# A change to a kernel

A Trainium2 kernel in Tile. Each change is traced through the code before it is run; then its result is given, and at the end why.

## The inputs

From the reference program:

~~~python
D_MODEL = 2048
BATCH = 1
SEQ = 1024
DEPTH = 1
DEC_BATCH = 8
DEC_SEQ = 16
PAST_LEN = 1024
CHUNK = 64
Q_BLOCK = 128
HEAD_DIM = 128
SB_HEADS = 8
RET_HEADS = 8
SB_WIDTH = SB_HEADS * HEAD_DIM
RET_WIDTH = RET_HEADS * HEAD_DIM
MIX_WIDTH = SB_WIDTH + RET_WIDTH
IN_WIDTH = 4 * SB_WIDTH + 4 * RET_WIDTH
ROPE_BASE = 10000.0
EPS = 1e-6
kernel_name = "sandwich_hymba_stickbreak_retention_step"
_drawn_inputs = setup_inputs
def setup_inputs(seed: int = 0) -> dict:
    key = jax.random.key(seed)
    ks = jax.random.split(key, 11)
    f32 = jnp.float32
    nrm = jax.random.normal
    return {
        "x_prompt": nrm(ks[0], (BATCH, SEQ, D_MODEL), f32),
        "x_sample": nrm(ks[1], (DEC_BATCH, DEC_SEQ, D_MODEL), f32),
        "cache_sb_k": nrm(ks[2], (DEPTH, DEC_BATCH, PAST_LEN, SB_HEADS, HEAD_DIM), f32),
        "cache_sb_v": nrm(ks[3], (DEPTH, DEC_BATCH, PAST_LEN, SB_HEADS, HEAD_DIM), f32),
        "state_ret": nrm(ks[4], (DEPTH, DEC_BATCH, RET_HEADS, HEAD_DIM, HEAD_DIM), f32),
        "norm_pre": 1.0 + 0.05 * nrm(ks[5], (DEPTH, D_MODEL), f32),
        "w_in": nrm(ks[6], (DEPTH, D_MODEL, IN_WIDTH), f32) * (D_MODEL ** -0.5),
        "sb_head_norm": 1.0 + 0.05 * nrm(ks[7], (DEPTH, SB_WIDTH), f32),
        "ret_head_norm": 1.0 + 0.05 * nrm(ks[8], (DEPTH, RET_WIDTH), f32),
        "w_out": nrm(ks[9], (DEPTH, MIX_WIDTH, D_MODEL), f32) * (MIX_WIDTH ** -0.5),
        "norm_post": 1.0 + 0.05 * nrm(ks[10], (DEPTH, D_MODEL), f32),
    }
def setup_inputs(seed=0):
    import zlib
    import numpy as np
    out = dict(_drawn_inputs(seed))
    spreads = {}
    factors = {}
    for name, (base, spread) in spreads.items():
        noise = np.random.default_rng([zlib.crc32(name.encode()), seed]).standard_normal(out[name].shape)
        drawn = base * np.exp(spread * noise) if base else spread * noise
        out[name] = __import__('jax').numpy.asarray(drawn.astype(out[name].dtype))
    for name, factor in factors.items():
        out[name] = (out[name] * factor).astype(out[name].dtype)
    return out
~~~

## The kernel

This version passes the check below. Parts that the changes do not touch are left out, as marked.

~~~python
import math
from contextlib import ExitStack, nullcontext
import concourse.bass as bass
import concourse.tile as tile
from concourse import mybir
from concourse._compat import with_exitstack
from concourse.masks import make_identity
F32 = mybir.dt.float32
F32R = mybir.dt.float32r
AF = mybir.ActivationFunctionType
ALU = mybir.AluOpType
PSUM = bass.MemoryType.PSUM
DRAM = bass.MemoryType.DRAM
P = 128
D = 2048
KT = D // P
H = 8
NB = 8
DS = 16
PAST = 1024
PT = 8
NT = PT + 1
SAMPLE = PT
WQ = 4
# ... lines 25 to 27 left out
PRE_CUT = 8
PRE_G = 2
D_REST = 8
# ... lines 31 to 34 left out
L_STEP = (46, 46)
# ... lines 36 to 39 left out
D_DTO = 34
D_DTI = 30
D_DTR = 8
V_BUFS = 6
D_RET = (7, 6)
D_RO = (32, 30)
# ... lines 46 to 58 stand in the diff
@with_exitstack
def tile_hybrid_step(
    ctx: ExitStack,
    tc: tile.TileContext,
    x_prompt,
    x_sample,
# ... lines 65 to 85 left out
):
    nc = tc.nc
    GROUPS = (
        dict(tiles=(0, 1, 2, 3, SAMPLE), pieces=((0, 256), (256, 384))),
        dict(tiles=(4, 5, 6, 7), pieces=((0, 512),)),
    )
# ... lines 92 to 96 left out
    NMAX = GROUPS[0]["n"]
    xs_flat = x_sample.rearrange("b t d -> (b t) d")
    ys_flat = y_sample.rearrange("b t d -> (b t) d")
    def x_rows(t):
        return x_prompt[0, t * P : (t + 1) * P, :] if t < PT else xs_flat
    def y_rows(t):
        return y_prompt[0, t * P : (t + 1) * P, :] if t < PT else ys_flat
    const = ctx.enter_context(tc.tile_pool(name="const", bufs=1))
    scr = ctx.enter_context(tc.tile_pool(name="scr", bufs=1, space=DRAM))
    mp = ctx.enter_context(tc.tile_pool(name="mp", bufs=1))
    wp = ctx.enter_context(tc.tile_pool(name="wp", bufs=4))
    accp = ctx.enter_context(tc.tile_pool(name="accp", bufs=2, space=PSUM))
    ident = const.tile([P, P], F32, name="ident")
    make_identity(nc, ident)
    eps = const.tile([P, 1], F32, name="eps")
    nc.vector.memset(eps, EPS)
    dec = const.tile([P, H, 8], F32, name="dec")
    gains = const.tile([P, 2, H], F32, name="gains")
    NB_TOK = GROUPS[1]["n"]
    s_h = scr.tile([P, KT, NB_TOK], F32, name="s_h")
# ... lines 117 to 127 stand in the diff
    def inv_rms(pool, ssq, n, name):
        shape = list(ssq.shape)
        v = pool.tile(shape, F32, name=f"{name}v")
        r = pool.tile(shape, F32, name=f"{name}r")
        u = pool.tile(shape, F32, name=f"{name}u")
        nc.vector.tensor_scalar(v, ssq, 1.0 / n, EPS, ALU.mult, ALU.add)
        nc.scalar.activation(r, v, AF.Sqrt)
        nc.vector.reciprocal(r, r)
        nc.vector.tensor_tensor(u, r, r, ALU.mult)
        nc.vector.tensor_tensor(u, u, v, ALU.mult)
        nc.vector.tensor_scalar(u, u, -0.5, 1.5, ALU.mult, ALU.add)
        nc.vector.tensor_tensor(r, r, u, ALU.mult)
        return r
# ... lines 141 to 143 left out
    product = [None]
    AFTER = mybir.DependencyInfo(mybir.DependencyClass.NoSync, mybir.DependencyReason.DATA)
    def place(inst):
        if product[0] is not None:
            tc.add_manual_dep(inst.ins, product[0].ins.name, AFTER, reason="placed behind a product")
    class Job:
        def __init__(self, steps, after=0):
            self.steps, self.at, self.done = steps, clock[0] + after, False
            jobs.append(self)
    def tick():
        clock[0] += 1
        for job in jobs:
            if job.at <= clock[0]:
                wait = next(job.steps, None)
                jobs.remove(job)
                if wait is None:
                    job.done = True
                else:
                    job.at = clock[0] + wait
                    jobs.append(job)
                return
    def drain(job):
        while job is not None and not job.done:
            tick()
    def moving_part(pool, n, q):
        return [pool.tile([P, WQ, n], F32R, name=f"m{s}{q}", tag=f"m{s}{q}") for s in "hl"]
    def moving(pool, n):
        return [list(x) for x in zip(*(moving_part(pool, n, q) for q in range(KT // WQ)))]
    def load_block(main, k, at, src):
        q, j = divmod(k, WQ)
        for o, m, ap in src(k):
            place(nc.sync.dma_start(main[1][q][:, j, at + o : at + o + m].bitcast(F32), ap))
    def cut_part(main, q, at, n):
        for j in range(0, WQ, 2):
            hi, lo = (x[q][:, j : j + 2, at : at + n] for x in main)
            place(nc.scalar.activation(hi, lo.bitcast(F32), AF.Copy))
            nc.vector.tensor_tensor(lo, lo.bitcast(F32), hi.bitcast(F32), ALU.subtract)
    FULL = "rq rk rv rg ret q k v sg", "rq rk rg ret q k sg"
    order = {
        0: [(step, h) for h in range(H) for step in FULL[h % 2].split()],
        1: [
# ... lines 185 to 192 stand in the diff
    TOGETHER = {(0, "k", 7): ("sg",), (1, "rq", 0): ("rk", "rg", "k"), (1, "rg", 7): ("sg",)}
    REFILL = {
# ... lines 195 to 201 stand in the diff
    def column_load(name, k0, k, col, width):
        def load():
            wr = wp.tile([P, k, width], F32, name=name, tag="wr")
            rows = slice(k0 * P, (k0 + k) * P)
            last_load[0] = nc.sync.dma_start(
                wr, w_in[0, rows, col : col + width].rearrange("(k p) e -> p k e", p=P)
            )
            return wr
        return load
    def both_load(k, lo):
        def load():
            wr = wp.tile([P, 2, 2 * P], F32, name="wrx", tag="wr")
            both = w_in[0, k * P : (k + 1) * P, :].rearrange("p (c e) -> p c e", c=2)
            last_load[0] = nc.sync.dma_start(wr, both[:, :, lo : lo + 2 * P])
            return wr
        return load
    def panel_load(k, lo, width):
        def load():
            wr = wp.tile([P, width], F32, name="wr3", tag="wr")
            last_load[0] = nc.sync.dma_start(wr, w_out[0, k * P : (k + 1) * P, lo : lo + width])
# ... lines 222 to 227 stand in the diff
        if step in ("v", "rv"):
            return [column_load("wrn", 2 * w, 2, at, 2 * P) for w in range(KT // 2)]
        return [column_load("wr", w * WQ, WQ, at, P) for w in range(KT // WQ)]
    last_load = [None]
    to_load = []
    for gi in range(2):
        skip = []
        for step, h in order[gi][1 - gi :]:
            if step == "ret" or (step, h) in skip:
                continue
            group = (step,) + TOGETHER.get((gi, step, h), ())
            skip += [(other, h) for other in group[1:]]
            loads = [projection_loads(other, h) for other in group]
            if len(group) == 1:
                to_load += loads[0]
# ... lines 243 to 252 stand in the diff
        for w in part:
            wr = first[w]() if first else take_w()
            wh = wp.tile([P, WQ, P], F32R, name="wh", tag="wh")
            wl = wp.tile([P, WQ, P], F32R, name="wl", tag="wl")
            split(wh, wl, wr)
            yield w, wh, wl
    def products(mov, acc, pieces, w, wh, wl):
        hi, lo = mov
        for j in range(WQ):
            for n, (lhs, rhs) in enumerate(((wh, hi), (wh, lo), (wl, hi))):
                for a, (o, m) in zip(acc, pieces):
                    last = nc.tensor.matmul(
# ... lines 265 to 273 left out
    def acc_banks(pieces):
        return [accp.tile([P, 512], F32, name=f"acc{i}", tag=f"acc{i}") for i in range(len(pieces))]
    def project(pieces, mov):
        acc = acc_banks(pieces)
        for w, wh, wl in load_w():
# ... lines 279 to 282 left out
        for half in range(2):
# ... lines 284 to 291 left out
    def replace_operand(n, load):
        main = [[], []]
        def begin(q):
            for x, y in zip(main, moving_part(mp, NMAX, q)):
                x.append(y)
            load(main, q)
        run.update(after=main, load=begin, split=lambda q: cut_part(main, q, 0, n))
    def project_rows(g, mov, dst, off):
        hi, lo = mov
        nt = len(g["tiles"])
        banks = [
            accp.tile([P, 2, 2 * P], F32, name=f"accn{b}", tag=f"acc{b % 2}") for b in range((nt + 1) // 2)
        ]
# ... lines 305 to 325 left out
        for b, bank in enumerate(banks):
# ... lines 327 to 331 left out
        hi, lo = mov
        banks = [accp.tile([P, 512], F32, name=f"accx{t}", tag=f"acc{1 - t // 2}") for t in range(4)]
# ... lines 334 to 347 left out
    with ExitStack() as s1:
        tp = s1.enter_context(tc.tile_pool(name="tp", bufs=1))
        ep = s1.enter_context(tc.tile_pool(name="ep", bufs=1))
        def evac_split(acc, hi, lo, off=0):
# ... lines 352 to 373 left out
        ends = {"d": None}
        pair = {}
# ... lines 376 to 386 left out
        mov = moving(mp, NMAX)
        g0 = GROUPS[0]
        with tc.tile_pool(name="p0", bufs=2) as p0, tc.tile_pool(name="p0s", bufs=1) as p0s, tc.tile_pool(
            name="p0p", bufs=4, space=PSUM
        ) as p0p:
# ... lines 392 to 398 left out
                ssq = p0.tile([P, 1], F32, name="ssq", tag="ssq")
# ... lines 400 to 411 left out
            tiles = g0["tiles"]
# ... lines 413 to 456 left out
            def stage_rest():
                for i, t in enumerate(GROUPS[1]["tiles"]):
                    hs = p0s.tile([P, KT, P], F32, name="hs", tag="hs")
# ... lines 460 to 470 left out
            job = Job(stage_rest(), D_REST)
            first = first_inputs(g0, mov, list(zip(acc, g0["pieces"])))
            drain(job)
        kq = s1.enter_context(tc.tile_pool(name="kq", bufs=1))
        zp = s1.enter_context(tc.tile_pool(name="zp", bufs=1))
        op = s1.enter_context(tc.tile_pool(name="op", bufs=2))
        late = s1.enter_context(ExitStack())
        ip = late.enter_context(tc.tile_pool(name="ip", bufs=1))
# ... lines 479 to 485 stand in the diff
        parf = par.rearrange("p a c j t -> p a (c j t)")
        def turn_out(src, tag, q=nc.gpsimd):
            m = src.shape[1] // 32
            s = scr.tile([m, P, 32], F32, name=tag)
            most = 28 if q is nc.gpsimd else m
            for lo in range(0, m, most):
# ... lines 492 to 497 left out
        def turn_in(s, raw, q=nc.sync):
# ... lines 499 to 537 left out
            def done(self, i):
                sq = op.tile([P, P], F32, name="sq", tag="sq", bufs=1)
                nc.scalar.activation(sq, self.o[:, i, :], AF.Square, accum_out=self.ssq[:, i : i + 1])
            def finish(self, b, h, gates, gate, dst):
                rs = inv_rms(op, self.ssq, P, "o")
                nc.vector.tensor_tensor(
                    self.o, self.o, rs.unsqueeze(2).to_broadcast([P, self.nt, P]), ALU.mult
                )
                flat = self.o.rearrange("p k d -> p (k d)")
                s = turn_out(flat, f"s_o{b}_{h}_{self.nt}")
                yield D_TO[phase[0]]
                turn_in(s, flat)
                yield D_TI[phase[0]]
                while gate not in gates:
                    yield 3
                gT = gates[gate]
                n = self.nt * P
                for k in range(self.nt):
                    c = slice(k * P, (k + 1) * P)
                    blk = op.tile([P, P], F32, name="oT", tag="oT", bufs=1)
                    untangle(blk, flat[:, c])
                    nc.vector.scalar_tensor_tensor(
                        gT[:, c], blk, gains[:, b, h : h + 1], gT[:, c], ALU.mult, ALU.mult
                    )
                nc.gpsimd.dma_start(dst, gT[:, :n])
# ... lines 563 to 635 left out
        def decode(h, qs, rest):
# ... lines 637 to 648 left out
            def load(m):
                s, j, c = chunk(m)
                kc = ip.tile([P, 512], F32, name="kc", tag="kc", bufs=4)
                for i in range(4):
                    (nc.gpsimd if i < 2 else nc.sync).dma_start(
                        kc[32 * i : 32 * i + 32, :].rearrange("p (k d) -> p k d", d=32),
                        cache_k[0, 2 * c + j, s * 512 : (s + 1) * 512, h, 32 * i : 32 * i + 32].rearrange(
                            "(k p) d -> p k d", p=32
                        ),
                    )
                return kc
# ... lines 660 to 719 left out
            for k in range(0, 8, 2):
# ... lines 721 to 725 left out
                done = None
                for kk in (k, k + 1):
                    vc = values[kk]
                    for c in range(4):
# ... lines 730 to 735 left out
                        done = done or mm
            out = Out(1, "os")
            od = out.o[:, 0, :]
            nc.vector.tensor_copy(od, po[:, 2 * P : 3 * P])
            for j in range(2):
                nc.vector.scalar_tensor_tensor(
# ... lines 742 to 748 stand in the diff
            def scores(i, kind):
                bs = slice(i * P, (i + 1) * P)
                ps = psz.tile([P, 512], F32, name="rs", tag="z")
                nc.tensor.matmul(ps[:, :P], rk[:, bs], rq[:, bs], start=True, stop=True)
                sc = op.tile([P, P], F32, name="sc", tag="sc")
                nc.vector.tensor_tensor(sc, ps[:, :P], dT[:, kind, :], ALU.mult)
# ... lines 755 to 765 left out
                elif SAMPLE in g["tiles"]:
# ... lines 767 to 795 left out
            if SAMPLE in g["tiles"]:
# ... lines 797 to 833 left out
        def ret_branch(gi, g, h, ret):
            rq, rk = ret["rq"], ret["rk"]
            nt = len(g["tiles"])
# ... lines 837 to 840 left out
            raw = out.o.rearrange("p k d -> p (k d)")
# ... lines 842 to 844 left out
            untangle(rkn[:, :n], raw)
            rkn = rkn.rearrange("p (k d) -> p k d", d=P)
            if SAMPLE in g["tiles"]:
                nc.vector.tensor_scalar(rkn[:, 5, :], rkn[:, 4, :], dec[:, h, 5:6], None, ALU.mult)
                nc.vector.tensor_scalar(rkn[:, 4, :], rkn[:, 4, :], dec[:, h, 4:5], None, ALU.mult)
            nc.vector.tensor_scalar(rkn[:, :4, :], rkn[:, :4, :], dec[:, h, 1:2], None, ALU.mult)
# ... lines 851 to 857 stand in the diff
            kn = ip.tile([P, n], F32, name="kn", tag="kn") if gi else ep.tile([P, n], F32, name="kn", tag="rkn")
            nc.vector.transpose(kn[:, : 4 * P], kT)
            if ks is not None:
                nc.vector.transpose(kn[:, 4 * P :], ks)
            for i in range(4):
                q, ds = slice(32 * i, 32 * i + 32), slice(32 * i, 32 * i + 32)
# ... lines 864 to 875 left out
            out = yield from stick_breaking(tiles, h, q2, keys, rest)
            vn = rest["vn"]
            nc.scalar.dma_start(
                v_prompt[0, 0, tiles[0] * P : (tiles[0] + 4) * P, h, :].rearrange("(t p) d -> p t d", p=P),
                vn[:, off : off + 4, :],
            )
# ... lines 882 to 888 stand in the diff
            def __init__(self, gi, h, last):
                self.gi, self.h, self.last = gi, h, last
                self.rest, self.ret = {}, {}
                self.sb_job = self.ret_job = self.sg_acc = self.q2 = self.k2 = None
                self.g = GROUPS[gi]
                self.tiles = self.g["tiles"][:4]
# ... lines 895 to 898 left out
            def drain_last(self, kind):
                if self.last:
                    drain(getattr(self.last, kind + "_job"))
                    drain({"sb": self.last.rest, "ret": self.last.ret}[kind]["end"])
            def do_rq(self):
                if (self.gi, "rq", self.h) in TOGETHER:
                    banks = [accp.tile([P, 512], F32, name="acc", tag=f"acc{i}") for i in (0, 0, 1, 1)]
                    done = self.end_rq, self.end_rk, self.end_rg, self.end_k
# ... lines 907 to 909 left out
            def end_rq(self, acc):
                if self.last:
                    drain(self.last.ret_job)
                self.ret["rq"] = rope(acc, "rq", *ropes)
            def do_rk(self):
                if "rk" not in self.ret:
                    self.end_rk(project(self.g["pieces"], mov))
            def end_rk(self, acc):
                self.ret["rk"] = rope(acc, "rk", *ropes)
            def do_rv(self):
                pair["r"] = ep.tile([P, 5, 2, P], F32, name="rv", tag="rv")
# ... lines 921 to 929 stand in the diff
                elif "rg" not in self.ret:
                    self.end_rg(project(self.g["pieces"], mov))
            def end_rg(self, acc):
                self.drain_last("ret")
                self.ret["rg"] = gate(acc, "rg")
# ... lines 935 to 938 left out
            def do_q(self):
                nonlocal ip
                acc = project(self.pieces, mov)
                while self.last and "scored" not in self.last.rest:
                    tick()
                if (self.gi, self.h) == (1, 0):
                    drain(self.last.sb_job)
# ... lines 946 to 951 stand in the diff
                    drain(run["dec"])
                    qs = kq.tile([P, P], F32, name="qs", tag="qs")
                    nc.scalar.activation(qs, acc[1][0][:, 2 * P : 3 * P], AF.Copy)
                    run["dec"] = Job(decode(self.h, qs, self.rest), D_DEC)
                if self.k2:
                    self.start_sb()
            def do_k(self):
                if (self.gi, "k", self.h) in TOGETHER:
# ... lines 960 to 965 left out
                    banks = [acc_banks(self.pieces) for _ in range(2)]
# ... lines 967 to 983 left out
                self.k2 = [kq.tile([P, NB_TOK], F32R, name=f"k{c}", tag=f"k{c}") for c in "hl"]
# ... lines 985 to 992 left out
                    old = [ip.tile([P, NB_TOK], F32R, name=f"kp{c}", tag=f"kold{c}") for c in "hl"]
# ... lines 994 to 1002 left out
            def do_v(self):
                if self.last:
                    drain(self.last.sb_job)
                pair["s"] = ip.tile([P, 5 + 3 * self.gi, 2, P], F32, name="vn", tag="vn")
                project_rows(self.g, mov, pair["s"], 4 * self.gi)
                self.own_v()
            def do_x(self):
                banks = project_both(mov)
                drain(self.last.sb_job)
                pair["s"] = ip.tile([P, 8, 2, P], F32, name="vn", tag="vn")
                pair["r"] = ep.tile([P, 5, 2, P], F32, name="rv", tag="rv")
                for t in (2, 3, 0, 1):
                    two = [banks[t][:, c * 2 * P : (c + 1) * 2 * P].rearrange("p (j d) -> p j d", d=P) for c in range(2)]
                    nc.scalar.activation(pair["s"][:, 4 + t], two[0], AF.Copy)
                    nc.vector.tensor_copy(pair["r"][:, t], two[1])
                self.ret["rv"] = pair["r"][:, :, 0, :]
                self.own_v()
            def own_v(self):
                vn = pair["s"][:, :, self.h % 2, :]
# ... lines 1022 to 1027 stand in the diff
                    acc = project(self.pieces, mov)
                self.drain_last("sb")
                sg = ep.tile([P, NB_TOK], F32, name="sg", tag="sg")
                for a, o, m in self.rows_of(acc):
                    gated(sg[:, o : o + m], a[:, :m])
                if self.sample:
                    drain(ends["d"])
                    gs = kq.tile([P, P], F32, name="gs", tag="gs")
                    gated(gs, acc[1][0][:, 2 * P : 3 * P])
                    self.rest["gs"] = gs
# ... lines 1038 to 1043 stand in the diff
                load_rope(gi)
            phase[0] = gi
            heads = []
            for h in range(H):
                heads.append(Head(gi, h, last))
                last = heads[-1]
# ... lines 1050 to 1101 stand in the diff
        drain(run["dec"])
        drain(ends["d"])
    with ExitStack() as s3:
# ... lines 1105 to 1223 stand in the diff
]
_OUTS = [
    (1, PT * P, D), (NB, DS, D), (1, 1, PT * P, H, P), (1, 1, PT * P, H, P), (1, 1, H, P, P),
    (1, NB, DS, H, P), (1, NB, DS, H, P), (1, NB, H, P, P),
]
def _constants():
    import numpy as np
    half = P // 2
# ... lines 1232 to 1265 left out
def kernel(**inputs):
# ... lines 1267 to 1270 left out
    data = {n: np.ascontiguousarray(inputs[n]) for n in _INS}
    data.update(_constants())
    args = [
        nc.dram_tensor(n, a.shape, mybir.dt.from_np(a.dtype), kind="ExternalInput").ap()
        for n, a in data.items()
    ]
    for i, shape in enumerate(_OUTS):
        args.append(nc.dram_tensor(f"out_{i}", shape, F32, kind="ExternalOutput").ap())
# ... lines 1279 to 1282 left out
~~~

## The check

Each version is built for the chip and then run in the instruction-level simulator with its race detector on. The run must end, and the outputs must be finite and agree with the reference within bounds. A version can fail by a data race, a semaphore race, a deadlock, NaN or inf, wrong values, a read of memory that it has not written, or a refusal by the build. The simulator fills memory that was never written with NaN and refuses most reads of bytes that still belong to an earlier tile. Tile gives a tile its slot at its first write; tiles of one tag take their slots in the order in which the code first writes them, while other ready work may be reordered; a deadlock over slots is found when the kernel is built. The race detector takes semaphore waits and drains, with what follows from them, as order. Queue order serves between TensorE's matmuls and transposes, except in the row-tile case below; on another engine it does not order a compute instruction's write after an earlier compute instruction's read, whatever the distance. It also counts as data races, when nothing orders them, two engines on one PSUM bank and 32-partition quadrant, reads included; two matmuls from different row tiles of one tiling mode into one bank and quadrant; and two Pool instructions in which different Q7 cores both read or both write the same 16 partitions, the cores being counted from each operand's start partition. A wait on an engine's compute instruction covers its earlier compute instructions. Most reads of SBUF or PSUM bytes last written under another tensor's name are refused, padding included.

## Change 1, to the kernel above

~~~diff
--- before.py
+++ after.py
@@ -46,13 +46,9 @@
 D_RI = (30, 30)
 D_TO = (40, 40)
 D_TI = (30, 34)
-D_OUT = 3
 D_KL = 29
 D_LATE = 28
-D_TAKE = 40
 D_FIN = 4
-D_AFTER = 62
-D_MQ = 4
 EPS = 1e-6
 SCALE = 1.0 / math.sqrt(P)
 LOG_GAMMA = [math.log(1.0 - 2.0 ** (-5.0 - h)) for h in range(H)]
@@ -117,11 +113,12 @@
     s_k = [scr.tile([P, NB_TOK], F32, name=f"s_k{h}") for h in range(H)]
     s_v = [scr.tile([P, 4, P], F32, name=f"s_v{h}") for h in range(H)]
     s_S = [scr.tile([P, P], F32, name=f"s_S{h}") for h in range(H)]
-    s_ys = [scr.tile([P, P], F32, name=f"s_ys{h}") for h in range(H)]
-    s_y = [
-        [scr.tile([P, g["n"]], F32, name=f"s_y{i}_{e}") for e in range(2 * H)]
-        for i, g in enumerate(GROUPS)
-    ]
+    s_ys = scr.tile([P, H, P], F32, name="s_ys")
+    s_y = [scr.tile([P, 2 * H, g["n"]], F32, name=f"s_y{i}") for i, g in enumerate(GROUPS)]
+    s_t = [scr.tile([P, H, 4, 512], F32, name=f"s_t{u}") for u in range(2)]
+    s_sum = [{n: scr.tile([P, H // 2, 512], F32, name=f"s_{n}_{q}") for n in ("S1", "S2", "s3", "s4")} for q in range(2)]
+    s_raw = scr.tile([P, 4, 512], F32, name="s_raw")
+    ssq_s = const.tile([P, 4], F32, name="ssq_s")
     def split(hi, lo, src):
         nc.scalar.activation(hi, src, AF.Copy)
         nc.vector.tensor_tensor(lo, src, hi.bitcast(F32), ALU.subtract)
@@ -185,8 +182,8 @@
             (s[:-1], int(s[-1]))
             for s in (
                 "rq0 rk0 rg0 k0 rv0 ret0 q0 v0 sg0 rq1 rk1 ret1 rg1 q1 k1 sg1 rq2 rk2 ret2 rg2 q2 k2 x2 sg2 "
-                "rq3 rk3 ret3 rg3 q3 k3 sg3 rq4 rk4 ret4 rg4 q4 k4 x4 sg4 rq5 rk5 ret5 q5 k5 rg5 sg5 "
-                "rq6 rk6 ret6 q6 k6 x6 sg6 rq7 q7 k7 rg6 rk7 ret7 rg7 sg7"
+                "rq3 rk3 ret3 rg3 q3 k3 sg3 rq4 rk4 ret4 rg4 q4 k4 x4 sg4 o4 rq5 rk5 ret5 q5 k5 rg5 sg5 o5 "
+                "rq6 rk6 ret6 q6 k6 x6 sg6 rq7 q7 k7 rg6 rk7 ret7 o6 o7 rg7 sg7"
             ).split()
         ],
     }
@@ -195,7 +192,7 @@
         0: {5: (("load", 0), ("load", 1)), 6: (("split", 0),), 7: (("split", 1),)},
         1: {2: (("load", 2),), 4: (("load", 3),), 6: (("split", 2),), 7: (("split", 3),)},
         2: {5: (("load", 0),), 6: (("load", 1),), 7: (("split", 0),)},
-        3: {0: (("split", 1),), 1: (("load", 2),), 2: (("load", 3),), 5: (("split", 2),), 7: (("split", 3),)},
+        3: {0: (("split", 1),), 1: (("load", 2),), 2: (("load", 3),)},
     }
     COLUMN = {"q": 0, "k": 1, "v": 2, "sg": 3, "rq": 4, "rk": 5, "rv": 6, "rg": 7}
     col = lambda i, h: i * H * P + h * P
@@ -222,6 +219,8 @@
             return wr
         return load
     def projection_loads(step, h):
+        if step == "o":
+            return [panel_load(k, (h - 4) * 512, 512) for k in range(KT)]
         if step == "x":
             return [both_load(k, col(COLUMN["v"], h)) for k in range(KT)]
         at = col(COLUMN[step], h)
@@ -243,10 +242,19 @@
             else:
                 for half in (slice(0, 2), slice(2, 4)):
                     to_load += [load for one in loads for load in one[half]]
-    for chunk in range(3):
-        for p in range(4):
-            width = 256 if (chunk, p) == (2, 3) else 512
-            to_load += [panel_load(k, p * 512, width) for k in range(KT)]
+    UNITS = tuple(zip((0, 0, 1, 1), (0, 1, 0, 1), ("1265734",) * 3 + ("1265374",)))
+    def mixed_load(name, u, k):
+        if name in "123":
+            rows, c = {"1": (k, 2 * u), "2": (H + k, 2 * u), "3": (H + k, 2 * u + 1)}[name]
+            return panel_load(rows, c * 512, 512)
+        def load():
+            wr = wp.tile([P, 512], F32, name="wrt", tag="wr")
+            last_load[0] = nc.sync.dma_start(wr, s_t[u][:, k, "5674".index(name), :])
+            return wr
+        return load
+    for half, u, names in UNITS:
+        for name in names:
+            to_load += [mixed_load(name, u, half * H // 2 + j) for j in range(H // 2)]
     def take_w():
         return to_load.pop(0)()
     def load_w(first=None, part=range(KT // WQ)):
@@ -479,7 +487,7 @@
         psz = s1.enter_context(tc.tile_pool(name="psz", bufs=2, space=PSUM))
         psa = s1.enter_context(tc.tile_pool(name="psa", bufs=1, space=PSUM))
         psd = s1.enter_context(tc.tile_pool(name="psd", bufs=1, space=PSUM))
-        par = const.tile([P, 2, 4, 2, DS], F32, name="par")
+        par = op.tile([P, 2, 4, 2, DS], F32, name="par", bufs=1)
         nc.vector.memset(par, 0.0)
         for j in range(2):
             nc.vector.memset(par[:, j, :, j, :], 1.0)
@@ -742,7 +750,7 @@
                     od, po[:, j * P : (j + 1) * P], dec[:, h, 6 + j : 7 + j], od, ALU.mult, ALU.add
                 )
             out.done(0)
-            ends["d"] = Job(out.finish(0, h, rest, "gs", s_ys[h]), 2)
+            ends["d"] = Job(out.finish(0, h, rest, "gs", s_ys[:, h, :]), 2)
         def retention(gi, g, h, out, rq, rk, rkn, rv):
             dT = op.tile([P, 2, P], F32, name="dT", tag="dT", bufs=1)
             nc.sync.dma_start(dT, c_dt[:, h])
@@ -851,7 +859,7 @@
             while "rv" not in ret:
                 yield 3
             yield from retention(gi, g, h, out, rq, rk, rkn, ret["rv"])
-            ret["end"] = Job(out.finish(1, h, ret, "rg", s_y[gi][H + h]), 2)
+            ret["end"] = Job(out.finish(1, h, ret, "rg", s_y[gi][:, H + h, :]), 2)
         def sb_branch(gi, tiles, h, q2, keys, kT, rest, ks):
             off = 4 * gi
             n = 4 * P if ks is None else 5 * P
@@ -882,7 +890,7 @@
             if gi == 0:
                 nc.scalar.dma_start(v_sample[0].rearrange("b t h d -> (b t) h d")[:, h, :], vn[:, 4, :])
                 nc.scalar.dma_start(s_v[h], vn[:, :4, :])
-            rest["end"] = Job(out.finish(0, h, rest, "sg", s_y[gi][h][:, : 4 * P]), 2)
+            rest["end"] = Job(out.finish(0, h, rest, "sg", s_y[gi][:, h, : 4 * P]), 2)
         def finished(job, end):
             return lambda: job is None or job.done and end["end"].done
         class Head:
@@ -921,9 +929,9 @@
                 project_rows(self.g, mov, pair["r"], 0)
             def do_rg(self):
                 if (self.gi, "rg", self.h) in TOGETHER:
-                    from_y = lambda k: [(0, 3 * P, s_y[0][k][:, : 3 * P])]
-                    replace_operand(
-                        3 * P, lambda main, q: [load_block(main, k, 0, from_y) for k in range(WQ * q, WQ * q + WQ)]
+                    run.update(
+                        load=lambda q: fill(SLOT[q], moving_part(mp, NMAX, q), 0, nc.sync),
+                        split=lambda q: cut(SLOT[q]),
                     )
                     banks = [acc_banks(self.pieces) for _ in range(2)]
                     project_together(banks, self.pieces, mov, REFILL[2], (self.end_rg, self.keep_sg))
@@ -946,6 +954,8 @@
                     drain(run["dec"])
                     late.close()
                     ip = s1.enter_context(tc.tile_pool(name="ip2", bufs=1))
+                    run["tq"] = s1.enter_context(tc.tile_pool(name="tq", bufs=1))
+                    run["sums"] = Job(column_sums(), 2 * D_LATE)
                 self.q2 = [kq.tile([P, NB_TOK], F32R, name=f"q{c}", tag=f"q{c}") for c in "hl"]
                 evac_split(acc, *self.q2)
                 if self.sample:
@@ -1022,6 +1032,27 @@
                 if self.gi == 1:
                     nc.sync.dma_start(vn[:, :4, :], s_v[self.h])
                 self.rest["vn"] = vn
+            def do_o(self):
+                c = self.h - 4
+                if c == 0:
+                    drain(run["ys"])
+                bank = accp.tile([P, 512], F32, name="acco", tag=f"acc{c % 2}")
+                hi, lo = mov
+                for k in range(KT):
+                    wr = take_w()
+                    wh = wp.tile([P, 512], F32R, name="who", tag="wh")
+                    wl = wp.tile([P, 512], F32R, name="wlo", tag="wl")
+                    split(wh, wl, wr)
+                    q, j = divmod(k, WQ)
+                    for n, (a, b) in enumerate(((hi, wh), (hi, wl), (lo, wh))):
+                        product[0] = nc.tensor.matmul(
+                            bank, a[q][:, j, NB_TOK:], b, start=(k == 0 and n == 0), stop=(k == KT - 1 and n == 2)
+                        )
+                        tick()
+                raw = run["tq"].tile([P, 512], F32, name="raw", tag="raw")
+                nc.scalar.activation(raw, bank, AF.Square, accum_out=ssq_s[:, c : c + 1])
+                nc.vector.tensor_copy(raw, bank)
+                nc.gpsimd.dma_start(s_raw[:, c, :], raw)
             def do_sg(self):
                 acc = self.sg_acc
                 if acc is None:
@@ -1038,6 +1069,87 @@
                 self.rest["sg"] = sg
         run = {"dec": None}
         last = None
+        mix = {}
+        def sample_rows(mov):
+            for q in range(4):
+                src = s_ys[:, WQ * q : WQ * q + WQ, :] if q < 2 else s_y[0][:, WQ * q : WQ * q + WQ, NB_TOK:]
+                place(nc.sync.dma_start(mov[1][q][:, :, NB_TOK:].bitcast(F32), src))
+                yield D_KL
+            for q in range(4):
+                cut_part(mov, q, NB_TOK, P)
+                yield D_KL
+        def column_sums():
+            for u in range(2):
+                for k in range(H):
+                    r = run["tq"].tile([P, 2, 2, 512], F32, name="tr", tag="tr")
+                    t = run["tq"].tile([P, 4, 512], F32, name="ts", tag="ts")
+                    for d in range(2):
+                        rows = slice((d * H + k) * P, (d * H + k + 1) * P)
+                        place(nc.sync.dma_start(
+                            r[:, d], w_out[0, rows, u * 1024 : u * 1024 + 1024].rearrange("p (c e) -> p c e", c=2)
+                        ))
+                    yield D_LATE
+                    place(nc.vector.tensor_tensor(t[:, 0], r[:, 0, 0], r[:, 0, 1], ALU.subtract))
+                    nc.vector.scalar_tensor_tensor(t[:, 1], t[:, 0], -1.0, r[:, 1, 1], ALU.mult, ALU.subtract)
+                    yield D_FIN
+                    place(nc.vector.tensor_tensor(t[:, 2], r[:, 1, 1], r[:, 0, 1], ALU.subtract))
+                    nc.vector.scalar_tensor_tensor(t[:, 3], t[:, 1], -1.0, r[:, 1, 0], ALU.mult, ALU.subtract)
+                    yield D_FIN
+                    place(nc.gpsimd.dma_start(s_t[u][:, k], t))
+                    yield D_LATE
+        def row_sums(q):
+            h0, h1 = slice(q * H // 2, (q + 1) * H // 2), slice(H + q * H // 2, H + (q + 1) * H // 2)
+            a11, a12, a21, a22 = (s_y[g][:, hs, :NB_TOK] for g in range(2) for hs in (h0, h1))
+            s = s_sum[q]
+            for name, first, more in (("S1", a21, a22), ("s3", a11, a21), ("S2", s["S1"], a11), ("s4", s["S2"], a12)):
+                place(nc.gpsimd.dma_start(s[name], first))
+                yield D_TI[1]
+                place(nc.gpsimd.dma_start(s[name], more, accum_op=ALU.add))
+                yield D_TI[1]
+        def fill(name, pair, q, queue):
+            h0, h1 = slice(q * H // 2, (q + 1) * H // 2), slice(H + q * H // 2, H + (q + 1) * H // 2)
+            mix[name] = pair
+            src = {"a11": (0, h0), "a12": (0, h1), "a22": (1, h1)}.get(name)
+            src = s_y[src[0]][:, src[1], :NB_TOK] if src else s_sum[q][name]
+            queue.dma_start(pair[1][:, :, :NB_TOK].bitcast(F32), src)
+        def cut(name):
+            for j in range(0, WQ, 2):
+                hi, lo = (x[:, j : j + 2, :NB_TOK] for x in mix[name])
+                nc.scalar.activation(hi, lo.bitcast(F32), AF.Copy)
+                nc.vector.tensor_tensor(lo, lo.bitcast(F32), hi.bitcast(F32), ALU.subtract)
+        SLOT = ("a11", "a12", "S2", "S1")
+        USES = {"1": "a11", "2": "a12", "6": "S2", "5": "S1", "7": "s3", "3": "s4", "4": "a22"}
+        def mixed_product(name, banks, ticks, refill={}, outer=False, done=None):
+            hi, lo = mix[USES[name]]
+            blocks = []
+            def one(k, p):
+                wh, wl = blocks[k]
+                ts = slice(p * P, (p + 1) * P)
+                for n, (a, b) in enumerate(((hi, wh), (hi, wl), (lo, wh))):
+                    product[0] = nc.tensor.matmul(
+                        banks[p], a[:, k, ts], b,
+                        start=(name in "125" and k == 0 and n == 0), stop=(k == H // 2 - 1 and n == 2),
+                        skip_group_check=True,
+                    )
+                    for _ in range(ticks):
+                        tick()
+                if done and k == H // 2 - 1:
+                    done(p)
+            for k in range(H // 2):
+                wr = take_w()
+                for act, q in refill.get(k, ()):
+                    run[act](q)
+                wh = wp.tile([P, 512], F32R, name="wh3", tag="wh")
+                wl = wp.tile([P, 512], F32R, name="wl3", tag="wl")
+                split(wh, wl, wr)
+                blocks.append((wh, wl))
+                if not outer:
+                    for p in range(4):
+                        one(k, p)
+            if outer:
+                for p in range(4):
+                    for k in range(H // 2):
+                        one(k, p)
         for gi in range(2):
             if gi:
                 mov = run["after"]
@@ -1050,52 +1162,19 @@
             if gi == 0:
                 heads[0].ret.update(zip(("rq", "rk", "rg"), first))
             for step, h in order[gi][4 - 4 * gi :]:
+                if (gi, step, h) == (1, "rq", 3):
+                    drain(ends["d"])
+                    run["ys"] = Job(sample_rows(mov), 2)
+                if (gi, step, h) == (1, "q", 6):
+                    run["rows"] = Job(row_sums(0), 2)
+                if (gi, step, h) == (1, "rg", 7):
+                    drain(run["rows"])
+                    drain(run["sums"])
                 getattr(heads[h], "do_" + step)()
-        main = run["after"]
-        def part(gi, tiles, mov, at):
-            return [(t, gi, mov, at + i * P) for i, t in enumerate(tiles)]
-        def fetch(chunk):
-            _, gi, mov, at = chunk[0]
-            n = len(chunk) * P
-            lo = GROUPS[gi]["tiles"].index(chunk[0][0]) * P
-            def src(k):
-                m = n - P if chunk[-1][0] == SAMPLE and k < H else n
-                got = [(0, m, s_y[gi][k][:, lo : lo + m])]
-                return got + ([(m, P, s_ys[k])] if m < n else [])
-            for k in range(KT + WQ):
-                if k < KT:
-                    load_block(mov, k, at, src)
-                q, j = divmod(k - WQ, WQ)
-                if q >= 0 and j == WQ - 1:
-                    cut_part(mov, q, at, n)
-                yield D_MQ
-        def out_panel(chunk, p, pools, ticks, refill={}, between=None, width=512):
-            pool = pools[p % len(pools)]
-            cols = slice(p * 512, p * 512 + width)
-            acc = [pool.tile([P, 512], F32, name="a3", tag=f"acc{n % 2}") for n in range(len(chunk))]
-            for k in range(KT):
-                wr = take_w()
-                for act, q in refill.get(k, ()):
-                    run[act](q)
-                if between and k % 6 == 5:
-                    with tc.issue_after(last_load[0].ins):
-                        next(between, None)
-                wh = wp.tile([P, width], F32R, name="wh3", tag="wh")
-                wl = wp.tile([P, width], F32R, name="wl3", tag="wl")
-                split(wh, wl, wr)
-                q, j = divmod(k, WQ)
-                for a, (_, _, (hi, lo), at) in zip(acc, chunk):
-                    ts = slice(at, at + P)
-                    nc.tensor.matmul(a[:, :width], hi[q][:, j, ts], wh, start=(k == 0), stop=False)
-                    nc.tensor.matmul(a[:, :width], hi[q][:, j, ts], wl, start=False, stop=False)
-                    product[0] = nc.tensor.matmul(
-                        a[:, :width], lo[q][:, j, ts], wh, start=False, stop=(k == KT - 1)
-                    )
-                    for _ in range(ticks):
-                        tick()
-            return acc
-        chunk1 = part(0, (0, 1, 2), main, 0)
-        panel0 = out_panel(chunk1, 0, (accp,), D_OUT, REFILL[3])
+        def four(pool):
+            return [pool.tile([P, 512], F32, name="a3", tag=f"acc{n % 2}") for n in range(4)]
+        chain = four(accp)
+        mixed_product("1", chain, 1, REFILL[3])
         for kind in ("ret", "sb"):
             drain(getattr(last, kind + "_job"))
             drain({"sb": last.rest, "ret": last.ret}[kind]["end"])
@@ -1105,119 +1184,133 @@
         c3 = s3.enter_context(tc.tile_pool(name="c3", bufs=1))
         rp = s3.enter_context(tc.tile_pool(name="rp", bufs=1))
         accq = s3.enter_context(tc.tile_pool(name="accq", bufs=2, space=PSUM))
+        for name in ("s3", "a22"):
+            pair3 = [c3.tile([P, H // 2, NB_TOK], F32R, name=f"{name}{c}") for c in "hl"]
+            fill(name, pair3, 0, nc.gpsimd)
         gpost = c3.tile([P, D], F32, name="gpost")
         nc.gpsimd.dma_start(gpost, norm_post[0].partition_broadcast(P))
-        LAST = slice(7 * 256, 8 * 256)
-        def keep_last(at):
-            hi, lo = main
-            for q in range(KT // WQ):
-                for j in range(0, WQ, 2):
-                    wr = wp.tile([P, 2, 256], F32, name="wr4", tag="wr")
-                    k = (q * WQ + j) * P
-                    nc.sync.dma_start(wr, w_out[0, k : k + 2 * P, LAST].rearrange("(k p) e -> p k e", p=P))
-                    split(hi[q][:, j : j + 2, at : at + 256], lo[q][:, j : j + 2, at : at + 256], wr)
-                    yield D_KL
-        def out_project(chunk, panel0=None, kept=None):
-            m = len(chunk)
-            parts = 4 if kept is None else 5
-            outs = [rp.tile([P, D], F32, name="out", tag="out", bufs=5) for _ in chunk]
-            ssq = rp.tile([P, m, 5], F32, name="ssq3", tag="ssq3", bufs=2)
-            xrs = []
-            def load_x_rows():
-                for t, _, _, _ in chunk:
-                    xr = rp.tile([P, D], F32, name="xr", tag="xr", bufs=3)
-                    nc.sync.dma_start(xr, x_rows(t))
-                    xrs.append(xr)
-                    yield
-            def squares(n, a, c, hold=lambda inst: inst):
+        outs = [[rp.tile([P, 512], F32, name=f"o{t}_{c}") for c in range(4)] for t in range(PT)]
+        ssq = rp.tile([P, PT, 4], F32, name="ssq3")
+        job = Job(row_sums(1), 2)
+        given = {}
+        xrs = {}
+        def give(t, c, bank):
+            o = outs[t][c]
+            n = given[t, c] = given.get((t, c), 0) + 1
+            end = n == (2 if t >= 4 and c % 2 == 0 else 4)
+            if n == 1:
+                nc.scalar.activation(o, bank, AF.Copy)
+            elif end and t >= 4:
+                nc.vector.scalar_tensor_tensor(o, bank, -1.0, o, ALU.mult, ALU.subtract)
+            else:
+                nc.vector.tensor_tensor(o, bank, o, ALU.add)
+            if end:
                 sq = rp.tile([P, 512], F32, name="sq3", tag="sq3")
-                hold(nc.scalar.activation(sq[:, : a.shape[1]], a, AF.Square, accum_out=ssq[:, n, c : c + 1]))
-            def gain(n, a, cols, hold=lambda inst: inst):
-                hold(nc.vector.tensor_tensor(outs[n][:, cols], a, gpost[:, cols], ALU.mult))
-            def scales(n0, n1):
-                tot = rp.tile([P, n1 - n0], F32, name="tot", tag="tot", bufs=2)
-                nc.vector.tensor_reduce(tot, ssq[:, n0:n1, :parts], mybir.AxisListType.X, ALU.add)
-                return inv_rms(rp, tot, D, f"out{n1 - n0}")
-            def most(n0, n1):
-                v = rp.tile([P, n1 - n0], F32, name="most", tag="most")
-                nc.vector.tensor_reduce(v, ssq[:, n0:n1, : parts - 1], mybir.AxisListType.X, ALU.add)
-                nc.vector.tensor_scalar(v, v, -4.0 / D, -4.0 * EPS, ALU.mult, ALU.add)
-                return v
-            def last_scale(n):
-                v, r, u = (rp.tile([P, 1], F32, name=f"last{c}", tag=f"last{c}", bufs=2) for c in "vru")
-                nc.vector.scalar_tensor_tensor(
-                    v, ssq[:, n, parts - 1 : parts], -4.0 / D, rest[:, n : n + 1], ALU.mult, ALU.add
-                )
-                nc.scalar.activation(r, v, AF.Sqrt, scale=-1.0)
-                nc.vector.reciprocal(r, r)
-                nc.vector.scalar_tensor_tensor(u, r, r, v, ALU.mult, ALU.mult)
-                nc.vector.scalar_tensor_tensor(u, u, 3.0, r, ALU.add, ALU.mult)
-                return u
-            def scale(n, rs, c, hold=lambda inst: inst):
-                o = outs[n][:, c * 512 : (c + 1) * 512]
-                hold(nc.vector.scalar_tensor_tensor(o, o, rs, xrs[n][:, c * 512 : (c + 1) * 512], ALU.mult, ALU.add))
-            def store(n, c, q):
+                nc.scalar.activation(sq, o, AF.Square, accum_out=ssq[:, t, c : c + 1])
+                nc.vector.tensor_tensor(o, o, gpost[:, c * 512 : (c + 1) * 512], ALU.mult)
+        def scale(t, c, rs, q):
+            o = outs[t][c]
+            cs = slice(c * 512, (c + 1) * 512)
+            nc.vector.scalar_tensor_tensor(o, o, rs, xrs[t][:, cs], ALU.mult, ALU.add)
+            q.dma_start(y_rows(t)[:, cs], o)
+        def rest_of(c):
+            v = rp.tile([P, 4], F32, name="most")
+            w = rp.tile([P, 4], F32, name="mostw")
+            nc.vector.tensor_reduce(v, ssq[:, 4:8, 0:2], mybir.AxisListType.X, ALU.add)
+            nc.vector.tensor_tensor(w, v, ssq[:, 4:8, c], ALU.add)
+            nc.vector.tensor_scalar(w, w, -4.0 / D, -4.0 * EPS, ALU.mult, ALU.add)
+            return w
+        def last_scale(t, c):
+            v, r, u = (rp.tile([P, 1], F32, name=f"last{x}", tag=f"last{x}", bufs=2) for x in "vru")
+            nc.vector.scalar_tensor_tensor(
+                v, ssq[:, t, c : c + 1], -4.0 / D, rest[0][:, t - 4 : t - 3], ALU.mult, ALU.add
+            )
+            nc.scalar.activation(r, v, AF.Sqrt, scale=-1.0)
+            nc.vector.reciprocal(r, r)
+            nc.vector.scalar_tensor_tensor(u, r, r, v, ALU.mult, ALU.mult)
+            nc.vector.scalar_tensor_tensor(u, u, 3.0, r, ALU.add, ALU.mult)
+            return u
+        def finish_first():
+            tot = rp.tile([P, 4], F32, name="tot")
+            nc.vector.tensor_reduce(tot, ssq[:, 0:4], mybir.AxisListType.X, ALU.add)
+            rs = inv_rms(rp, tot, D, "out")
+            for t in range(4):
+                for c in range(4):
+                    scale(t, c, rs[:, t : t + 1], nc.gpsimd)
+        def finish_sample():
+            v = rp.tile([P, 1], F32, name="sv")
+            nc.vector.tensor_reduce(v, ssq_s, mybir.AxisListType.X, ALU.add)
+            rs = inv_rms(rp, v, D, "smp")
+            for c in range(4):
                 cs = slice(c * 512, (c + 1) * 512)
-                q.dma_start(y_rows(chunk[n][0])[:, cs], outs[n][:, cs])
-            def take_all(acc, p, width, *hold):
-                for n in range(m):
-                    squares(n, acc[n][:, :width], p, *hold)
-                    gain(n, acc[n][:, :width], slice(p * 512, p * 512 + width), *hold)
-                    yield 2
-            rows = load_x_rows()
-            taking = None
-            for p in range(4):
-                width = 512 if kept is None or p < 3 else 256
-                if p == 0 and panel0:
-                    taking = Job(take_all(panel0, 0, 512, place), D_TAKE)
-                    continue
-                acc = out_panel(chunk, p, (accp, accq), 1, {}, rows if p >= 2 else None, width)
-                drain(taking)
-                for _ in take_all(acc, p, width):
-                    pass
-            if kept is None:
-                def close():
-                    rs = scales(0, m)
-                    yield D_FIN
-                    for n in range(m):
-                        for c in range(4):
-                            scale(n, rs[:, n : n + 1], c, place)
-                            store(n, c, nc.gpsimd)
-                            yield D_FIN
-                ends["o"] = Job(close(), 2 * D_FIN)
-                return
-            drain(ends["o"])
-            drain(job)
-            rest = most(0, m)
-            for n, (_, _, (hi, lo), at) in enumerate(chunk):
-                a = accp.tile([P, 512], F32, name="a4", tag=f"acc{n % 2}")[:, :256]
-                ts = slice(at, at + P)
-                for k in range(KT):
-                    q, j = divmod(k, WQ)
-                    wh, wl = (main[c][q][:, j, kept : kept + 256] for c in range(2))
-                    nc.tensor.matmul(a, hi[q][:, j, ts], wh, start=(k == 0), stop=False)
-                    nc.tensor.matmul(a, hi[q][:, j, ts], wl, start=False, stop=False)
-                    nc.tensor.matmul(a, lo[q][:, j, ts], wh, start=False, stop=(k == KT - 1))
-                squares(n, a, 4)
-                rs = last_scale(n)
-                gain(n, a, LAST)
-                for c in (0, 1, 2, 3):
-                    scale(n, rs, c)
-                    store(n, c, nc.sync)
-        side = moving(c3, P)
-        chunk2 = part(1, (4, 5), main, 3 * P), part(1, (6,), side, 0)
-        chunk3 = part(0, (3, SAMPLE), main, 0), part(1, (7,), main, 2 * P)
-        ready = [Job(fetch(c), D_LATE) for c in chunk2]
-        out_project(chunk1, panel0)
-        for job in ready:
-            drain(job)
-        ready = [Job(fetch(c), D_AFTER) for c in chunk3]
-        out_project(chunk2[0] + chunk2[1])
-        for job in ready:
-            drain(job)
-        keep = 3 * P
-        job = Job(keep_last(keep), D_KL)
-        out_project(chunk3[0] + chunk3[1], kept=keep)
+                raw = rp.tile([P, 512], F32, name="rawc", tag="rawc")
+                xr = rp.tile([P, 512], F32, name="xrc", tag="xrc")
+                nc.gpsimd.dma_start(raw, s_raw[:, c, :])
+                nc.gpsimd.dma_start(xr, xs_flat[:, cs])
+                yield
+                nc.vector.tensor_tensor(raw, raw, gpost[:, cs], ALU.mult)
+                nc.vector.scalar_tensor_tensor(raw, raw, rs, xr, ALU.mult, ALU.add)
+                nc.gpsimd.dma_start(ys_flat[:, cs], raw)
+                yield
+        rest = [None]
+        due = {1: ["S2"], 2: ["S1"], 3: ["s3"], 4: ["a22"]}
+        ROWS_AT = {"1": (0, 0), "6": (2, 2), "5": (4, 3), "3": (6, 1)}
+        step = 0
+        sample = finish_sample()
+        for n, (half, u, names) in enumerate(UNITS):
+            final = n == 3
+            pools = (accp, accq) if n % 2 == 0 else (accq, accp)
+            banks = {}
+            for name in names:
+                if step:
+                    banks[name] = (
+                        four(pools[name in "25"]) if name in "125" else banks["1" if name in "674" else "5"]
+                    )
+                else:
+                    banks[name] = chain
+                for combo in due.pop(step, ()):
+                    cut(combo)
+                x1, x2 = 2 * u, 2 * u + 1
+                to = {"1": (0, x1), "2": (0, x1), "6": (0, x2), "3": (0, x2), "7": (4, x2), "5": (4, x2), "4": (4, x1)}
+                base, c = to[name]
+                def done(p):
+                    give(base + p, c, banks[name][p])
+                    if final and name == "4":
+                        t = 4 + p
+                        u_ = last_scale(t, c)
+                        for cc in range(4):
+                            scale(t, cc, u_, nc.sync)
+                if step:
+                    mixed_product(name, banks[name], 1, outer=final and name == "4", done=done)
+                else:
+                    for p in range(4):
+                        done(p)
+                if final and name == "3":
+                    finish_first()
+                if final and name == "7":
+                    rest[0] = rest_of(x2)
+                if n == 1:
+                    next(sample, None)
+                    next(sample, None)
+                used = USES[name]
+                if name == "2":
+                    fill("s4", mix["a12"], half, nc.gpsimd)
+                    due.setdefault(step + 2, []).append("s4")
+                elif name == "3" and not final:
+                    fill("a12", mix["s4"], half if u == 0 else 1, nc.gpsimd)
+                    due.setdefault(step + 2, []).append("a12")
+                elif (half, u) == (0, 1):
+                    if name == "1":
+                        drain(job)
+                    fill(used, mix[used], 1, nc.gpsimd)
+                    due.setdefault(step + 2, []).append(used)
+                if final and name in ROWS_AT:
+                    t, q = ROWS_AT[name]
+                    for i, s in enumerate("hl"):
+                        xr = mp.tile([P, D], F32, name="xr", tag=f"m{s}{q}")
+                        nc.gpsimd.dma_start(xr, x_rows(t + i))
+                        xrs[t + i] = xr
+                step += 1
 _INS = [
     "x_prompt", "x_sample", "cache_sb_k", "cache_sb_v", "state_ret", "norm_pre", "w_in",
     "sb_head_norm", "ret_head_norm", "w_out", "norm_post",
~~~

### Trace

1. The hunks in order.
 - Four constants go.
 - `s_ys` becomes a single DRAM tile and `s_y` one per group. `s_t`, `s_sum`, `s_raw` and const `ssq_s` are new.
 - Order 1 gains `o4`..`o7`. `REFILL[3]` loses two splits.
 - `projection_loads` gains "o". The last loads become `UNITS` and `mixed_load`.
 - `par` moves from `const` to `op`.
 - Three `finish` destinations become slices.
 - `do_rg` refills through `fill` and `cut`. `do_q` opens pool `tq` and starts `column_sums`.
 - `do_o`, `sample_rows`, `row_sums` and `mixed_product` are new.
 - The last stage becomes seven-product blocks over `accp` and `accq`, with 32 output tiles.

2. Algebra.
 - `column_sums` gives t0 = B11-B12, t1 = -t0-B22, t2 = B22-B12 and t3 = -t1-B21. With T1 = B12-B11 and T2 = B22-T1 these are -T1, -T2, T3 and T4.
 - `row_sums` gives S1 = a21+a22, S2 = S1+a11, s3 = a11+a21 and s4 = S2+a12. These are the Winograd sums with the second row block negated: -S1, -S2, S3, S4.
 - Product 6 is S2·t1 = (-S2)(-T2), right. Product 5 is S1·t0 = (-S1)(T1), right. Product 4 is a22·T4, which equals minus the Winograd term, so it adds.
 - C12 = 1+6+5+3: `give` sends bank "1" after 6 and bank "5" after 3. Negated C22 = 1+6+7+5 and C21 = 1+6+7+4 follow likewise.
 - `scalar_tensor_tensor(o, bank, -1.0, o, ALU.mult, ALU.subtract)` is -(bank+o), which restores the sign.

3. Counts in `give`. Rows t<4 get two contributions per half in each column (1,2 or 6,3), so 4 ends them. For t>=4, odd columns get 5 and 7, again 4. Even columns get only "4", once per half, and `2 if t >= 4 and c % 2 == 0` says so.

4. Does "6" continue bank "1" after it was read? `start=(name in "125" ...)` is false for 6, and the Trainium skill's PSUM page has a matmul without the first flag add where the bit is set. Engine reads leave the bits, and each tile has its own bank, so no other start clears them. The reads between are ordered by tile dependencies. "2" and "5" take the other pool's banks. In unit 1 the pools swap: "1" takes accq after product 3's reads and "2" takes accp after product 4's, both traced earlier. No slot cycle forms.

5. Operands over time.
 - `REFILL[2]` loads a11 and a12 and cuts a11. `REFILL[3]` at k=0 cuts a12, at k=1 loads S2, at k=2 loads S1.
 - `due` cuts S2 at step 1 (used at 2), S1 at 2 (used at 3), s3 at 3 (used at 4) and a22 at 4 (used at 6).
 - s4 is filled over a12 after step 1, cut at 3, and used at 5. a12 returns after step 5, is cut at 7 and used at 8.
 - In unit 1 each spent operand is refilled with half 1. Product 4's, at step 13, is cut at 15 and used at 20. In unit 3, `"1265374"`, s4 is cut at position 3 and used at 4. Every use follows its cut.

6. Are the sums complete before they are read? `row_sums(0)` starts at q6. Heads 0..3 of both branches are traced by `drain_last` at rg4 and sg4. It is drained at rg7, before the S2 load. `row_sums(1)` is created after the last heads' drains, and `drain(job)` precedes the first half-1 fill. The accumulating DMAs are issued on gpsimd, as the DMA page requires. Each copy and add names one DRAM tile, so their order is tracked.

7. Sample rows. `drain(ends["d"])` at rq3 follows `drain(run["dec"])` at q0, so head 7's job is the one drained, and its gate was set in group 0. `s_y[0][:, 8.., 512:]` is the SAMPLE column block, since SAMPLE is fifth. `sample_rows` writes low columns 512..639 for all four quarters, then cuts them. `do_o` drains it at c=0. Only then does `a[q][:, j, NB_TOK:]` read. Stationary [128,128] against moving [128,512] fits one bank.

8. Weight order: "o" adds 16 `panel_load`s and `do_o` pops 16. Each of 28 products adds 4 and pops 4. In the outer product four `wh` and four `wl` live at once in 4 slots each. T blocks are popped only after `drain(run["sums"])`.

9. Final scaling. `rest_of(3)` reads columns 0, 1 and 3 of rows 4..7. Column 3 ends with product 7 in the last unit, just before the call. `finish_first` runs after product 3, when rows 0..3 have all four squares. xr tiles 0..3 were loaded after "1" and "6", 4 and 5 after "5", 6 and 7 after "3". Their slots, m·0, m·2, m·3 and m·1, hold operands that are spent at those points. v = -4x, r = 1/(2√x), and (u+3)·r is 1/√x with a correction. `finish_sample` needs nine `next` calls and gets fourteen.

10. Space in the last stage, in bytes.
 - mp: 8 × 4·640·4 = 81920. wp: 3 tags × 4 × 2048 = 24576. s3 and a22 pairs: 4 × 8192 = 32768.
 - gpost 8192, outputs 32 × 2048 = 65536, and sq3, rawc, xrc 6144.
 - The sum is 219136 (214 KiB) before the small tiles and `const`.
 - The SBUF page gives 224 KiB active and about 208 usable after a 16 KiB descriptor scratch. Under that default the total is 6144 bytes over.
 - Is the default in force? The lines that create `nc` (1267 to 1270) are left out. Two printed facts bear on it. `most = 28 if q is nc.gpsimd` caps a Pool DMA at 28·128 = 3584 short runs, 224 per engine. That suits a descriptor ring well below 16 KiB.
 - Moving `par`, 1024 bytes, out of `const` helps only where `op` is not open, as in this stage. That points to a limit near 216 KiB or above. It does not close; it stays the main doubt.

11. Space in stage s1: `tq` adds 8192 + 8192 + 2048 bytes beside `ip2`, in the area that `late.close()` freed of the four `kc` slots (8192) and decode's other tiles. The total cannot be formed from the printed lines.

12. Legality. DVE adds take at most one PSUM input, and their SBUF inputs all start at partition 0. In `do_o`, ACT and DVE both read one bank, ordered as same-bank accesses by tile dependencies. `raw` is rewritten after the Square, also tracked. `place` only ties an instruction to an earlier product, so its edges alone make no cycle. Each xr covers all 8192 bytes it later reads, and a11-type tiles are read only in columns 0..511, which `fill` wrote in lo and `cut` in hi.

13. Weighing. No ordering, index or algebra fault was found. The riskiest new access is the read of `s_sum` in `fill`, closed by `drain(run["rows"])` and `drain(job)`. The leading way to fail is the build refusing the 214 KiB of the last stage, if the descriptor scratch is at its default size; the 28-row cap and the `par` move speak against that. The forecast is a pass, with space as the reservation.

Verdict before the run: it passes the check (chance of passing: 69 in 100).

### Result

The version passed the check. It also gave the right result on a Trainium2 chip.

## Why change 1 passed

A near version read memory that it had not written, or went out of bounds:

~~~text
RuntimeError: Attempt to read data for sbuf tensor mh2_21644 (id: 3238) accessed memory that's potentially conflicting with
  - mh2_13177 (line 166, id: 1707)
~~~

From that version to this one:

~~~diff
--- before.py
+++ after.py
@@ -1254,5 +1254,5 @@
                 yield
         rest = [None]
-        due = {3: ["s3"], 4: ["a22"]}
+        due = {1: ["S2"], 2: ["S1"], 3: ["s3"], 4: ["a22"]}
         ROWS_AT = {"1": (0, 0), "6": (2, 2), "5": (4, 3), "3": (6, 1)}
         step = 0
~~~

The easiest place to break is the hi half of S2 and S1. `REFILL[3]` calls `load` for slots 2 and 3, and `fill` writes only `pair[1]`, the lo half. In the old kernel the entries `5: (("split", 2),)` and `7: (("split", 3),)` wrote hi. They are gone, and a loop over `range(H // 2)` stops at k=3, so it would never reach them.

Here `due = {1: ["S2"], 2: ["S1"], 3: ["s3"], 4: ["a22"]}` makes `cut` copy lo into hi. S2 is cut at the start of step 1 and first read by product "6" at step 2; S1 is cut at step 2 and read by product "5" at step 3.

The near version lacks those two entries. `SLOT[2]` is "S2", whose hi tile has tag `mh2`. The refused read of `mh2_21644` conflicts with `mh2_13177`, another `mh2` tile: hi had not been written under the new name when it was read (without the two entries its first `cut` would come only at step 11). That the reader is product "6" is likely, since the message does not name the instruction. S1's missing cut would fail alike (not run).

The rule, from the stated check and the message, is that most reads of bytes still belonging to an earlier tile are refused. On a chip the near version would likely multiply stale hi data (not run).

The trace in hindsight. The forecast was right. Step 5 decided it: it placed each cut before its use, S2 "at step 1 (used at 2)" and S1 "at 2 (used at 3)", which the near version's run confirms.

Step 5 is false in one detail: "In unit 1 each spent operand is refilled with half 1". Product "2" refills a12's pair with s4 of half 0, by `fill("s4", mix["a12"], half, nc.gpsimd)`; the later refill after product "3" is a12 of half 1.

Step 2 has a sign slip: with t0 = -T1, product 5 is (-S1)(-T1), not "(-S1)(T1)"; its conclusion that the product is right stands. Step 9's "nine `next` calls" is one more than the work needs: the last store is issued on the eighth call, and a ninth would only end the generator.

Step 10's sum recounts to 219136 bytes, 6144 over 208 KiB; the build accepted it, so that default limit did not bind. Its reading of `most = 28` and of the `par` move was a guess, as `nc`'s creation is left out. Step 11 rested on left-out lines; the build settles it too.

To carry over. When a refill schedule moves from one table to another, check for every operand that each half of the pair, hi as well as lo, is written under its new tile before the first product that reads it.
